# A change to a kernel

A Trainium2 kernel in raw Bass. Each change is traced through the code before it is run; then its result is given, and at the end why.

## The inputs

From the reference program:

~~~python
D_MODEL = 1024
BATCH = 1
SEQ = 128
DEPTH = 2
DEC_BATCH = 1
DEC_SEQ = 256
PAST_LEN = 128
F32 = jnp.float32
NEG = -1e30
GRID_W = 64
HEAD_DIM = 64
SCALE = HEAD_DIM ** -0.5
ROPE_BASE = 10000.0
EPS = 1e-6
HG_HEADS = 4
HG_DK = 64
HG_DV = 64
HG_W = HG_HEADS * HG_DK
HG_CHUNK = 16
WIN_HEADS = 6
WIN_KV = 2
WIN = 128
POOL_GROUPS = 4
POOL_GC = 64
POOL_W = POOL_GROUPS * POOL_GC
POOL_SIZES = (2, 4, 8, 16)
NA_HEADS = 4
NA_KH = 8
NA_KW = 16
NA_QW = 16
NA_SPAN = NA_QW + NA_KW
QBLK = 128
N_BRANCH = 4
BRANCH_W = (HG_W, WIN_HEADS * HEAD_DIM, POOL_W, NA_HEADS * HEAD_DIM)
MIX_W = sum(BRANCH_W)
IN_SIZES = (HG_W, HG_W, HG_W, HG_W, HG_W,
            WIN_HEADS * HEAD_DIM, WIN_KV * HEAD_DIM, WIN_KV * HEAD_DIM,
            POOL_W,
            NA_HEADS * HEAD_DIM, NA_HEADS * HEAD_DIM, NA_HEADS * HEAD_DIM)
IN_COLS = sum(IN_SIZES)
N_EXPERTS = 32
TOP_K = 4
D_EXPERT = 256
D_SHARED = 256
ROUTED_SCALE = 2.5
MOE_BLK = 128
~~~

The reference program's inputs, by name, type and shape:

~~~text
x_prompt: float32 [1, 128, 1024]
x_sample: float32 [1, 256, 1024]
cache_win_k: float32 [1, 2, 128, 2, 64]
cache_win_v: float32 [1, 2, 128, 2, 64]
cache_na_k: float32 [1, 2, 128, 4, 64]
cache_na_v: float32 [1, 2, 128, 4, 64]
state_hgrn: float32 [1, 2, 2, 4, 64, 64]
c: float32 [1, 1024]
c_ctx: float32 [1024]
w_mod: float32 [2, 1024, 6144]
b_mod: float32 [2, 6144]
norm1_g: float32 [2, 1024]
norm2_g: float32 [2, 1024]
w_in: float32 [2, 1024, 2944]
w_mgate: float32 [2, 1024, 4096]
b_mgate: float32 [2, 4096]
hg_lb: float32 [2, 2, 256]
hg_onorm: float32 [2, 64]
win_qn: float32 [2, 64]
win_kn: float32 [2, 64]
win_sink: float32 [2, 6]
pool_w: float32 [2, 4, 64, 64]
pool_scale: float32 [2, 256]
na_qn: float32 [2, 64]
na_kn: float32 [2, 64]
na_rpb: float32 [2, 4, 15, 31]
w_branch: float32 [2, 1152, 1024]
w_out: float32 [2, 1024, 1024]
w_router: float32 [2, 1024, 32]
b_router: float32 [2, 32]
w_eg: float32 [2, 32, 1024, 256]
w_eu: float32 [2, 32, 1024, 256]
w_ed: float32 [2, 32, 256, 1024]
w_sg: float32 [2, 1024, 256]
w_su: float32 [2, 1024, 256]
w_sd: float32 [2, 256, 1024]
~~~

## The kernel

This version passes the check below. Parts that the changes do not touch are left out, as marked.

~~~python
import concourse.bass as bass
from concourse import mybir
from contextlib import ExitStack
F32 = mybir.dt.float32
ALU = mybir.AluOpType
ACT = mybir.ActivationFunctionType
AX = mybir.AxisListType
P = 128
D = 1024
KC = D // P
T = 384
NT = T // P
# ... lines 13 to 17 left out
CH = 16
TC = P // CH
NCH = T // CH
NH = 10
NE = 32
# ... lines 23 to 27 left out
DSLOT = 2 * D
HB = P // 2
# ... lines 30 to 32 left out
NBANK = 4
PADU = 416
# ... lines 35 to 43 left out
CN = {}
# ... lines 45 to 53 left out
class Cursor:
    def __init__(self, order):
        self.order, self.at = order, 0
    def next(self):
        i = self.order[self.at]
        self.at = (self.at + 1) % len(self.order)
        return i
    def restart(self, order=None):
        self.at = 0
        if order is not None:
            self.order = order
FULL = 8
EXTRA = 18
PAIR_KINDS = "fhhfh" * 3 + "fhhh"
def expert_plan():
    jobs, unit_of = [], [0] * NE
    full, half = 0, FULL
# ... lines 71 to 83 left out
JOBS, UNIT_OF = expert_plan()
NPAIR = len(PAIR_KINDS)
NSTAT = 2 * NPAIR
NU = NSTAT + 2 * (1 + EXTRA)
NUX = NU + 2
LOOP_PAIR = 9
DEEP = 5
LOOP_JOB = sum(units[0] < 2 * LOOP_PAIR for _, units in JOBS)
SHARED = T // HB
# ... lines 93 to 97 left out
def job_down(x):
    return (1 + x + (x >= LOOP_JOB)) % 4
# ... lines 100 to 108 left out
BRANCH_CHUNKS = ((0, 1), (2, 3, 4), (5, 6), (7, 8))
# ... lines 110 to 117 stand in the diff
        order, held = [], {}
        def take(name):
            held[name] = free.pop(0)
            order.append(held[name])
        def give(name):
            free.append(held.pop(name))
        def passing(n):
# ... lines 125 to 131 stand in the diff
                    take("branch")
                if u % 4 == 0:
                    take("gate")
                if u % 4 == 3:
# ... lines 136 to 154 stand in the diff
        [(1, 1024, 128), (1, 1152, 128), (0, 1280, 256)],
# ... lines 156 to 158 left out
GROUPS = [(b, tr, c0, n, t) for b, groups in enumerate(PROJ) for tr, c0, n in groups
# ... lines 160 to 166 left out
def build(nc, A, O):
    ctx = ExitStack()
    with ctx:
        def sb(name, shape):
            return ctx.enter_context(nc.sbuf_tensor(name, shape, F32))
        def sem(name):
            return ctx.enter_context(nc.semaphore(name))
# ... lines 174 to 180 left out
        mod_rows = sb("mod_rows", [P, 512])
        uT = sb("uT", [P, 2, PADU])
# ... lines 183 to 191 left out
        mT = sb("mT", [P, DEPTH, 6, KC, 2])
# ... lines 193 to 198 stand in the diff
        small = sb("small", [P, 64])
# ... lines 200 to 222 left out
        row_index = ib("row_index", [P, NUX // 2], I32)
# ... lines 224 to 229 left out
        sum_d = [nc.dram_tensor(f"expert_sums{b}", [2 * T, D // 2], F32, kind="Internal").ap() for b in range(2)]
# ... lines 231 to 246 left out
        QE, KE, QX, L, C, DD = (ar(2, T) for _ in range(6))
        S = ar(2, SROW, HD)
        kdN = ar(NT, 256)
        VX = ar(4, TC * HD)
# ... lines 251 to 265 left out
        gb = [con[:, CN["first"][0] + T * k:CN["first"][0] + T * k + T] for k in range(2)]
# ... lines 267 to 273 left out
        aT = [ar(P), ar(P)]
        hN = ar(NT, D)
        XG = [ar(D), ar(D)] + [hN[:, t, :] for t in range(NT)]
# ... lines 277 to 288 left out
        dslots = [nat_flat[:, 0:DSLOT], nat_flat[:, DSLOT:2 * DSLOT], dslot_arena,
                  hT[:, :, :].rearrange("p a b -> p (a b)")[:, 0:DSLOT]]
# ... lines 291 to 296 stand in the diff
        def c_(name):
            return con[:, CN[name][0]:CN[name][1]]
        def s_(name):
            return sm[:, SM[name][0]:SM[name][1]]
        ident = c_("ident")
        vfull = [sem(f"vfull{i}") for i in range(NBANK)]
        vfree = [sem(f"vfree{i}") for i in range(NBANK)]
        afull = [sem(f"afull{i}") for i in range(NBANK)]
        afree = [sem(f"afree{i}") for i in range(NBANK)]
# ... lines 306 to 308 left out
        params_in = sem("params_in")
        mod_rows_ready = sem("mod_rows_ready")
        h_scaled = sem("h_scaled")
        late_params_in = sem("late_params_in")
        con_in = sem("constants_in")
        shift_known = sem("shift_of_the_first_norm_known")
# ... lines 315 to 326 left out
        f_ready = sem("f_ready")
        logf_ready = sem("logf_ready")
# ... lines 329 to 363 left out
        at_ready = sem("at_ready")
# ... lines 365 to 370 left out
        jobs_sp, jobs_pool, jobs_pe, jobs_act = (sem(f"job_count_ready_{e}") for e in ("sp", "pool", "pe", "act"))
        dloaded = [sem(f"down_slot_loaded{i}") for i in range(4)]
        dfreed = [sem(f"down_slot_freed{i}") for i in range(4)]
# ... lines 374 to 383 left out
        rows_out = [sem(f"rows_gathered{i}") for i in range(DEEP)]
        sums_out = [sem(f"sums_added{i}") for i in range(2)]
        sums_zeroed = sem("second_sums_zeroed")
        acc_added = sem("both_sums_added")
        table_ready = sem("table_ready")
        xg_free = sem("xg_free")
# ... lines 390 to 397 stand in the diff
        def head_scales(eng, ops, k):
# ... lines 399 to 412 left out
        def _(sp):
            cur = Cursor(SLOTS[0])
            def load(parts, s=None):
                s = cur.next() if s is None else s
# ... lines 417 to 422 stand in the diff
                    return A[name][bass.ds(l, 1)].rearrange("l a b -> (l a) b")
# ... lines 424 to 432 stand in the diff
                    two, nb = PASSES[p], u // 4
                    if u % 8 == 0:
                        def rows(s):
# ... lines 436 to 448 left out
                for p in range(2):
                    for u in range(UNITS):
                        if u % 4 == 0:
                            branch_and_gate(p, u)
                        if p == 0 and u == EARLY_UNITS - 1:
                            sp.wait_ge(bias_wanted, 1).then_inc(bias_wanted, -1)
                            for h in range(4):
                                for t in range(2):
                                    for r2 in range(2):
                                        src = A["rpb"][bass.ds(l, 1), h, :]
                                        ap = bass.AP(tensor=src.tensor, offset=src.offset + (4 + 2 * t + r2) * 31 - 48,
# ... lines 460 to 471 stand in the diff
                    return x.rearrange("p (i w) -> p i w", w=PIECE)
                load(lambda s: [(in_pieces(s[:, :]), pieces(A["w_shared_up"][bass.ds(l, 1)]))])
                def load_down(i, src):
                    sp.wait_ge(dfreed[i], 1).then_inc(dfreed[i], -1)
                    sp.dma_start(in_pieces(dslots[i]), src).then_inc(dloaded[i], 16)
                sp.wait_ge(attention_done, 1).then_inc(attention_done, -1)
                sp.wait_ge(kv_stored, 64).then_inc(kv_stored, -64)
# ... lines 479 to 482 left out
                sp.wait_ge(experts_ranked, 1).then_inc(experts_ranked, -1)
                for x, (r, _) in enumerate(JOBS):
                    if x == LOOP_JOB:
                        sp.wait_ge(jobs_sp, 1).then_inc(jobs_sp, -1)
                        with sp.Fori(0, job_rounds(sp)) as j:
                            load(lambda s: [(in_pieces(s[:, :]), expert("w_up", bass.ds(j + NE, 1)))], loop_slot(l))
                            load_down(LOOP_DOWN, expert("w_down", bass.ds(j + NE, 1)))
                    load(lambda s: [(in_pieces(s[:, :]), expert("w_up", slice(r, r + 1)))], job_slot(l, x))
# ... lines 491 to 496 stand in the diff
        @block.gpsimd
        def _(pool):
# ... lines 499 to 505 left out
            def add(index, b, out):
                pool.wait_ge(yj_ready, 1).then_inc(yj_ready, -1)
                pool.indirect_dma_start(sum_d[b], bass.IndirectOffsetOnAxis(ap=index.bitcast(U32), axis=0), Y[b], None,
# ... lines 509 to 515 stand in the diff
                u = uT[:, :, :]
# ... lines 517 to 541 left out
                pool.sem_inc(na_ready_act, 1)
# ... lines 543 to 551 left out
                for q in range(DEEP):
# ... lines 553 to 559 stand in the diff
                        nc.gpsimd.tensor_copy(sum_now[:, :], sum_index[:, NSTAT:NSTAT + 2])
                        pool.drain()
                        gather_late(late_first_out)
                    if u == 2 * LOOP_PAIR:
                        pool.wait_ge(late_first_out, 16 * (l + 1))
                        pool.sem_inc(late_rows_in[l], 1)
                        with pool.Fori(0, job_rounds(pool)) as j:
# ... lines 567 to 569 left out
                            pool.sem_inc(yj_free[1], 1)
# ... lines 571 to 577 left out
                    if u % 2 == 0 and u // 2 + DEEP < NPAIR:
                        q = u // 2 + DEEP
                        gather(row_index[:, q:q + 1], q % DEEP, rows_out[q % DEEP])
                    if u > 0 and u != 2 * LOOP_PAIR:
# ... lines 582 to 589 stand in the diff
            release = []
            def mm(out, lhsT, rhs, start, stop, last=False):
                i = nc.tensor.matmul(out, lhsT, rhs, start=start, stop=stop, skip_group_check=True)
                if release and not last:
                    i.then_inc(release.pop(0), 1)
                return i
            def group(ring, body):
                b = ring.next()
                banks, full, free = (vb, vfull, vfree) if ring is v else (ab, afull, afree)
                pe.wait_ge(free[b], 1).then_inc(free[b], -1)
                last = body(banks[b])
                last.then_inc(full[b], 1)
# ... lines 602 to 616 left out
            def trans(bank, blocks):
                for k, x in enumerate(blocks):
                    last = nc.tensor.transpose(bank[:, P * k:P * k + P], x, ident)
                return last
# ... lines 621 to 639 left out
            def down(b, w, full=vfull[2:]):
                pe.wait_ge(at_ready, 1).then_inc(at_ready, -1)
                pe.wait_ge(vfree[2 + b], 1).then_inc(vfree[2 + b], -1)
                for i in range(2):
                    for k in range(2):
                        last = mm(vb[2 + b][HB * k:HB * k + HB, :], aT[b][:, HB * i:HB * i + HB],
                                  w[:, D * i + 512 * k:D * i + 512 * k + 512], i == 0, i == 1, i == 1)
                last.then_inc(full[b], 1)
# ... lines 648 to 650 left out
            for i in range(4):
                pe.sem_inc(dfreed[i], 1)
            for s in range(NSLOT):
# ... lines 654 to 660 stand in the diff
                        for c in range(KC):
                            q = 32 * (c % 4)
                            last = mm(o[q:q + 32, :], scT[:, c, :], wview(w)[:, c, :], c < 4, c >= 4, c == KC - 1)
# ... lines 664 to 674 stand in the diff
                def project(i):
# ... lines 676 to 689 left out
                    if i + 1 == len(GROUPS) or GROUPS[i + 1][0] != b:
# ... lines 691 to 699 stand in the diff
                for r in range(2):
# ... lines 701 to 711 left out
                            def ds(o):
                                for h2 in range(2):
                                    h = 2 * pr + h2
                                    last = mm(o[64 * h2:64 * h2 + 64, :], kdN[:, t, 64 * h:64 * h + 64], VX[:, h, :],
                                              True, True)
                                return last
# ... lines 718 to 807 left out
                gated(PASSES[0], EARLY_UNITS)
# ... lines 809 to 815 stand in the diff
                    group(a, lambda o: trans(o, [sP[i % 2][:, P * k:P * k + P] for k in range(4)]))
# ... lines 817 to 823 stand in the diff
                        q = slice(op, op + 64)
                        mm(o[q, 0:P], nat[:, 0, vcol:vcol + 64], pT[i % 2][:, 0, :], True, True)
                        for t in (1, 2):
                            k0 = 1 + 3 * (t - 1)
                            last = run(o[q, P * t:P * t + P],
                                       [(nat[:, 1, vcol:vcol + 64], pT[i % 2][:, k0, :]),
                                        (nat[:, 2, vcol:vcol + 64], pT[i % 2][:, k0 + 1, :]),
                                        (vc[:, ccol:ccol + 64], pT[i % 2][:, k0 + 2, :])])
# ... lines 832 to 846 stand in the diff
                for c in range(KC):
                    group(v, lambda o: run(o[:, 0:T], [(wview(wo[k // 4][1], 4)[:, k % 4, c:D:KC], merged[:, k, :])
# ... lines 849 to 863 stand in the diff
                        run(o[:, NE * t:NE * t + NE],
                            [(c_("ones"), chosen[:, u, :]) for u in range(t)] + [(c_("before"), chosen[:, t, :])])
# ... lines 866 to 868 left out
                def down_slot(i):
                    pe.wait_ge(dloaded[i], 16).then_inc(dloaded[i], -16)
# ... lines 871 to 908 left out
                def unit_down(u, i, first, last):
                    if first:
                        pe.wait_ge(dloaded[i], 16).then_inc(dloaded[i], -16)
                    down(u % 2, dslots[i])
                    if last:
                        release.append(dfreed[i])
                def late_jobs():
                    pe.wait_ge(jobs_pe, 1).then_inc(jobs_pe, -1)
                    with pe.Fori(0, job_rounds(pe)):
# ... lines 918 to 927 left out
                        pe.wait_ge(dloaded[LOOP_DOWN], 16).then_inc(dloaded[LOOP_DOWN], -16)
# ... lines 929 to 932 left out
                before = None
                for x, (_, units) in enumerate(JOBS):
                    if x == LOOP_JOB:
                        unit_down(*before)
                        before = None
                        flush()
                        late_jobs()
# ... lines 940 to 946 stand in the diff
                                rows_gathered(u // 2 + 1)
# ... lines 948 to 959 stand in the diff
            f = nc.scalar.activation
            def empty(body):
                b = a.next()
                act.wait_ge(afull[b], 1).then_inc(afull[b], -1)
                body(ab[b]).then_inc(afree[b], 1)
            def tell(s):
                act.drain().then_inc(s, 1)
            for b in range(NBANK):
                act.sem_inc(afree[b], 1)
# ... lines 969 to 971 left out
            act.dma_start(bm[:, :, :].rearrange("p a b -> p (a b)"), A["bm"]).then_inc(params_in, 16)
# ... lines 973 to 976 left out
            for l in range(DEPTH):
                a.restart()
                act.dma_start(sm[:, :], A["sm"][bass.ds(l, 1)].rearrange("l p n -> (l p) n")).then_inc(params_in, 16)
                def late_params():
                    for dst, name in ((kcT[:, :, :].rearrange("p a b -> p (a b)"), "kcT"),
                                      (vc[:, :], "vc"), (s0[:, :, :].rearrange("p a b -> p (a b)"), "s0"),
                                      (poolw[:, :, :].rearrange("p a b -> p (a b)"), "poolw")):
                        act.dma_start(dst, A[name][bass.ds(l, 1)].rearrange("l p n -> (l p) n"))\
                            .then_inc(late_params_in, 16)
                    act.dma_start(wr[:, :, :], A["w_router"][bass.ds(l, 1)].rearrange("l (p c) n -> (l p) c n", c=KC))\
                        .then_inc(late_params_in, 16)
# ... lines 988 to 996 left out
                def shift(k):
                    for c in range(KC):
# ... lines 999 to 1019 stand in the diff
                tell(gates_in)
                def projected(i):
                    _, tr, c0, n, t = GROUPS[i]
# ... lines 1023 to 1090 left out
                for i in range(NH):
# ... lines 1092 to 1094 left out
                    act.sem_inc(s_free, 1)
                    if i + 1 < NH:
# ... lines 1097 to 1103 stand in the diff
                        act.wait_ge(fin_stored, 16).then_inc(fin_stored, -16)
                    empty(lambda o: f(yT[op:op + 64, yc, :], o[op:op + 64, 0:T], ACT.Copy))
# ... lines 1106 to 1115 stand in the diff
                for t in range(NT):
                    for g in range(2):
# ... lines 1118 to 1123 stand in the diff
                    return f(si[b], vb[b][:, 0:P], ACT.Silu)
# ... lines 1125 to 1162 left out
                for u in range(NSTAT):
                    if u == 2 * LOOP_PAIR:
                        late_jobs()
                    silus(u % 2).then_inc(si_ready, 1)
# ... lines 1167 to 1178 stand in the diff
            vec = nc.vector
            def settle():
                dve.drain()
            def tell(s):
                dve.drain().then_inc(s, 1)
            def empty(body):
                b = v.next()
                dve.wait_ge(vfull[b], 1).then_inc(vfull[b], -1)
                body(vb[b]).then_inc(vfree[b], 1)
            for b in range(NBANK):
                dve.sem_inc(vfree[b], 1)
            for b in range(2):
                dve.sem_inc(gb_free, 1)
            vec.memset(scT[:, :, :], 0.0)
            tell(scT_cleared)
            for b in range(2):
                dve.sem_inc(yj_free[b], 1)
            for b in range(DEEP):
                dve.sem_inc(xg_free, 1)
            dve.wait_ge(start_in, 32).then_inc(start_in, -32)
# ... lines 1199 to 1233 stand in the diff
                        at = 4 * (b % 2)
                        return vec.tensor_tensor(mT[:, lm, b // 2, at:at + 4, :], o[:, 0:8].rearrange("p (n x) -> p n x", x=2),
                                                 bias, ALU.add)
                    empty(add)
# ... lines 1238 to 1245 left out
                def norm(k):
                    for c in range(KC):
                        for g, (t0, t1) in enumerate(((0, P), (P, T))):
                            last = vec.scalar_tensor_tensor(hT[:, c, t0:t1], xT[:, c, t0:t1], modA[:, k, c, g:g + 1],
                                                            rstd[:, t0:t1], ALU.mult, ALU.mult)
# ... lines 1251 to 1270 stand in the diff
                tot = small[:, 0:48]
                for r in range(2):
# ... lines 1273 to 1276 left out
                    dve.wait_ge(logf_ready, 1).then_inc(logf_ready, -1)
                    vec.tensor_scalar(sig[r][:, :, :], sig[r][:, :, :], -1.0, 1.0, ALU.mult, ALU.add)
                    vec.tensor_tensor_scan(flat(C), c_("first"), flat(L), 0.0, ALU.mult, ALU.add)
# ... lines 1280 to 1444 left out
                for i in range(NH):
# ... lines 1446 to 1477 stand in the diff
                vec.tensor_tensor(sbr[:, :, 0:NE], sc[:, :, :], s_("brout").unsqueeze(1).to_broadcast([P, NT, NE]), ALU.add)
# ... lines 1479 to 1485 left out
                    vec.match_replace(rep[:, t, :], top8[:, t, :], sbr[:, t, :], -3e38)
# ... lines 1487 to 1492 stand in the diff
                settle()
# ... lines 1494 to 1498 left out
                dve.wait_ge(vfull[b], 1).then_inc(vfull[b], -1)
# ... lines 1500 to 1503 left out
                vec.scalar_tensor_tensor(key, cnt, float(NE), c_("jobs")[:, 0:NE], ALU.mult, ALU.subtract)
# ... lines 1505 to 1509 left out
                vec.tensor_tensor(at_rank, along(rank), across(c_("jobs")[:, 0:NE]), ALU.is_equal)
# ... lines 1511 to 1601 left out
                def out_rows(b, dst):
                    dve.wait_ge(vfull[2 + b], 1).then_inc(vfull[2 + b], -1)
                    vec.tensor_copy(dst, vb[2 + b][:, :]).then_inc(vfree[2 + b], 1)
                def unit_rows(b):
                    dve.wait_ge(yj_free[b], 1).then_inc(yj_free[b], -1)
                    out_rows(b, Y[b])
                    tell(yj_ready)
# ... lines 1609 to 1625 left out
                for u in range(NSTAT):
                    if u == 2 * LOOP_PAIR:
                        unit_rows((u - 1) % 2)
                        with dve.Fori(0, job_rounds(dve)) as j:
                            for b in range(2):
                                weighted(b, unit_gate[:, bass.ds(2 * j + (NSTAT + b), 1)])
# ... lines 1632 to 1645 stand in the diff
def constants():
# ... lines 1647 to 1693 left out
def kernel(**inputs):
# ... lines 1695 to 1743 left out
    for k, arr in h.items():
        arr = np.ascontiguousarray(arr)
        arrays["in_" + k] = arr
        A[k] = nc.dram_tensor("in_" + k, arr.shape, mybir.dt.from_np(arr.dtype), kind="ExternalInput").ap()
# ... lines 1748 to 1757 left out
~~~

## The check

Each version is built for the chip and then run in the instruction-level simulator with its race detector on. The run must end, and the outputs must be finite and agree with the reference within bounds. A version can fail by a data race, a semaphore race, a deadlock, NaN or inf, wrong values, a read of memory that it has not written, or a refusal by the build. The simulator fills memory that was never written with NaN and refuses most reads of bytes that still belong to an earlier tile.

## Change 1, to the kernel above

~~~diff
--- before.py
+++ after.py
@@ -110,8 +110,12 @@
 PASSES = ((2, 0), (1, 3))
 UNITS = 2 * KC
 EARLY_UNITS = 6
-MODS = [(0, b) for b in range(4, 12)] + [(1, b) for b in (2, 3, 0, 1) + tuple(range(4, 12))]
-NMOD1 = len(MODS) - NH
+START_MODS = [(0, b) for b in (2, 3, 0, 1)]
+ATT_MODS = [[(0, b) for b in range(4, 11)], [(1, b) for b in range(6, 10)]]
+GAP_MODS = [[(0, 11), (1, 2)], [(1, 10), (1, 11)]]
+TOP_MODS = [(1, 3)]
+TAIL_MODS = [(1, 0), (1, 1)]
+NORM_MODS = [(1, 4), (1, 5)]
 def slot_plan():
     free, slots, jobs = list(range(NSLOT)), [], []
     for l in range(DEPTH):
@@ -125,7 +129,7 @@
             for _ in range(n):
                 take("once")
                 give("once")
-        passing(6 + 4 * (l == 0))
+        passing(6 + (len(START_MODS) if l == 0 else len(TAIL_MODS) + len(NORM_MODS)))
         for p in range(2):
             for u in range(UNITS):
                 if u % 8 == 0:
@@ -136,19 +140,18 @@
                     give("gate")
                 if u % 8 == 7:
                     give("branch")
-                if l == 0 and mod_after(p, u) is not None:
-                    passing(len(mod_after(p, u)))
+                if mod_after(l, p, u) is not None:
+                    passing(1)
         take("out0"), take("out1"), give("out0"), give("out1")
+        passing(len(GAP_MODS[l]) + (len(TOP_MODS) if l == 0 else 0))
         take("shared")
         slots.append(order)
         jobs.append(free + [held["shared"]])
         free = list(jobs[-1])
     return slots, jobs
-def mod_after(p, u):
-    if p == 0:
-        i = u - EARLY_UNITS - 1
-        return None if i < 0 else (i, i + 1) if u == UNITS - 1 else (i,)
-    return (NH + u,) if u < NMOD1 else None
+def mod_after(l, p, u):
+    i = u - EARLY_UNITS - 1
+    return i if p == 0 and 0 <= i < len(ATT_MODS[l]) else None
 SLOTS, JOB_SLOTS = slot_plan()
 PROJ = [[(1, 0, 128), (1, 128, 128), (1, 256, 128), (1, 384, 128)],
         [(1, 512, 128), (1, 640, 128), (0, 768, 256)],
@@ -193,6 +196,8 @@
         bm = sb("bm", [P, DEPTH, 96])
         modA = sb("modA", [P, 2, KC, 2])
         rstd = sig[1][:, 0, :]
+        uT_flat = uT[:, :, :].rearrange("p a b -> p (a b)")
+        mod_pair = [mod_rows[:, :], uT_flat[:, 0:512]]
         lb = sb("lb", [P, DEPTH, 4])
         lbw = sb("lbw", [P, 8, 4])
         lbl = sb("lbl", [P, 2, 4])
@@ -291,6 +296,10 @@
         acc_flat = yT[:, 0:8, :].rearrange("p a b -> p (a b)")
         acc = acc_flat.rearrange("p (t n) -> p t n", n=D)
         acc_second = merged_flat.rearrange("p (t n) -> p t n", n=D)
+        acc_now = [sum_d[b].rearrange("(k t p) n -> t p k n", k=2, p=P) for b in range(2)]
+        Ylast = XG[(NPAIR - 1 - DEEP + 1) % DEEP].rearrange("p (k n) -> p k n", k=2)
+        last_hot = gb[0]
+        last_token = small[:, 60:61]
         Ysh = acc_flat.rearrange("p (t n) -> p t n", n=D // 2)
         vb = [ctx.enter_context(nc.psum_tensor(f"vb{i}", [P, 512], F32)) for i in range(NBANK)]
         ab = [ctx.enter_context(nc.psum_tensor(f"ab{i}", [P, 512], F32)) for i in range(NBANK)]
@@ -390,8 +399,9 @@
         xt_ready = sem("xt_ready")
         yj_ready = sem("job_output_ready")
         yj_free = [sem(f"job_output_free{i}") for i in range(2)]
-        routed_done = sem("routed_done")
-        acc_in = sem("acc_in")
+        routed_done = [sem(f"first_sums_complete_{e}") for e in ("sp", "act")]
+        last_rows_ready = sem("rows_of_the_last_pair_ready")
+        acc_in = [sem(f"sums_of_tokens_in{t}") for t in range(NT)]
         y_ready = sem("y_ready")
         y_stored = sem("y_stored")
         block = ctx.enter_context(nc.Block())
@@ -417,6 +427,10 @@
                 sp.wait_ge(freed[s], 1).then_inc(freed[s], -1)
                 for dst, src in parts(slots[s]):
                     sp.dma_start(dst, src).then_inc(loaded[s], 32 // len(parts(slots[s])))
+            def sums_back():
+                sp.wait_ge(routed_done[0], 1).then_inc(routed_done[0], -1)
+                for t in range(NT):
+                    sp.dma_start(acc[:, t, :].rearrange("p (k n) -> p k n", k=2), acc_now[0][t]).then_inc(acc_in[t], 16)
             for l in range(DEPTH):
                 cur.restart(SLOTS[l])
                 def layer(name, l=l):
@@ -424,9 +438,15 @@
                 def columns(name, b, w=512, l=l):
                     load(lambda s: [(s[:, 0:KC * w].rearrange("p (c n) -> p c n", c=KC),
                                      layer(name, l).rearrange("(p c) n -> p c n", c=KC)[:, :, 512 * b:512 * b + w])])
+                def mods(which):
+                    for lm, b in which:
+                        columns("w_mod", b, l=lm)
                 if l == 0:
-                    for b in (2, 3, 0, 1):
-                        columns("w_mod", b)
+                    mods(START_MODS)
+                else:
+                    mods(TAIL_MODS)
+                    sums_back()
+                    mods(NORM_MODS)
                 for b in range(6):
                     columns("w_in", b, min(512, 2944 - 512 * b))
                 def branch_and_gate(p, u):
@@ -460,12 +480,14 @@
                                                      ap=[[1, 64], [31, 4], [1, 64]])
                                         sp.dma_start(raw[64 * r2:64 * r2 + 64, 2 * h + t, :]
                                                      .rearrange("p (a b) -> p a b", b=64), ap).then_inc(bias_in, 16)
-                        if l == 0 and mod_after(p, u):
-                            for i in mod_after(p, u):
-                                columns("w_mod", MODS[i][1], l=MODS[i][0])
+                        if mod_after(l, p, u) is not None:
+                            mods([ATT_MODS[l][mod_after(l, p, u)]])
                 for half in range(2):
                     load(lambda s: [(s[:, :].rearrange("p (c n) -> p c n", c=4),
                                      layer("w_out")[512 * half:512 * half + 512, :].rearrange("(c p) n -> p c n", c=4))])
+                mods(GAP_MODS[l])
+                if l == 0:
+                    mods(TOP_MODS)
                 def pieces(x):
                     return x.rearrange("l i p w -> (l p) i w")
                 def in_pieces(x):
@@ -491,6 +513,7 @@
                     if x == 2:
                         sp.wait_ge(h_read, 1).then_inc(h_read, -1)
                     load_down(job_down(x), expert("w_down", slice(r, r + 1)))
+            sums_back()
             sp.wait_ge(y_ready, 1).then_inc(y_ready, -1)
             sp.dma_start(O["yT"], xT[:, :, :]).then_inc(y_stored, 16)
             sp.wait_ge(y_stored, 16)
@@ -509,7 +532,7 @@
                                         bounds_check=2 * T - 1, oob_is_err=False, compute_op=ALU.add).then_inc(out, 16)
             for l in range(DEPTH):
                 def added(u):
-                    pool.wait_ge(sums_out[u % 2], 16 * (NSTAT // 2 * l + u // 2 + 1))
+                    pool.wait_ge(sums_out[u % 2], 16 * ((NSTAT // 2 - 1) * l + u // 2 + 1))
                     pool.sem_inc(yj_free[u % 2], 1)
                 pool.wait_ge(pooled_in, 1).then_inc(pooled_in, -1)
                 inv = c_("inv").rearrange("p (a b) -> p a b", b=PADU)
@@ -553,7 +576,7 @@
                     gather(row_index[:, q:q + 1], q, rows_out[q])
                 pool.wait_ge(shared_stored, 32).then_inc(shared_stored, -32)
                 pool.wait_ge(sums_zeroed, 16).then_inc(sums_zeroed, -16)
-                for u in range(NSTAT):
+                for u in range(NSTAT - 2):
                     if u == 2 * (LOOP_PAIR - 2):
                         pool.wait_ge(jobs_pool, 1).then_inc(jobs_pool, -1)
                         nc.gpsimd.tensor_copy(row_now[:, :], row_index[:, NPAIR:NPAIR + 1])
@@ -582,8 +605,9 @@
                         added(u - 1)
                     if u == 2 * LOOP_PAIR - 1:
                         added(u)
-                added(NSTAT - 1)
-                pool.sem_inc(routed_done, 1)
+                added(NSTAT - 3)
+                for e in range(2):
+                    pool.sem_inc(routed_done[e], 1)
         @block.tensor
         def _(pe):
             v, a, sl = Cursor(range(NBANK)), Cursor(range(NBANK)), Cursor(SLOTS[0])
@@ -654,7 +678,7 @@
                 pe.sem_inc(freed[s], 1)
             pe.wait_ge(silu_c_ready, 1).then_inc(silu_c_ready, -1)
             for l in range(DEPTH):
-                v.restart(), a.restart(), sl.restart(SLOTS[l])
+                v.restart(), a.restart()
                 def mod_block():
                     s, w = slot()
                     def block(o):
@@ -664,11 +688,11 @@
                         return last
                     group(a, block)
                     release.append(freed[s])
-                def mod_turned():
+                def mod_turned(rows=mod_rows):
                     pe.wait_ge(mod_rows_ready, 1).then_inc(mod_rows_ready, -1)
                     def fold(o):
                         for n in range(4):
-                            last = mm(o[:, 2 * n:2 * n + 2], mod_rows[:, P * n:P * n + P], c_("fold"), True, True, True)
+                            last = mm(o[:, 2 * n:2 * n + 2], rows[:, P * n:P * n + P], c_("fold"), True, True, True)
                         return last
                     group(v, fold)
                 block_slot = {}
@@ -691,9 +715,14 @@
                         release.append(freed[s])
                 mean_square()
                 if l == 0:
-                    for _ in range(4):
+                    for _ in START_MODS:
                         mod_block()
                         mod_turned()
+                else:
+                    for _ in NORM_MODS:
+                        mod_block()
+                    for k in range(len(NORM_MODS)):
+                        mod_turned(mod_pair[k])
                 for i in range(EARLY):
                     project(i)
                 pe.wait_ge(vproj_done, 1).then_inc(vproj_done, -1)
@@ -809,7 +838,7 @@
                 for i in range(NH):
                     if i + 1 < NH:
                         scores(i + 1)
-                    if l == 0 and i > 0:
+                    if 0 < i <= len(ATT_MODS[l]):
                         mod_turned()
                     vcol, ccol, _, op = head_place(i)[4:]
                     pe.wait_ge(p_ready, 1).then_inc(p_ready, -1)
@@ -817,7 +846,7 @@
                     group(a, lambda o: trans(o, [sP[i % 2][:, P * k:P * k + P] for k in range(4, 7)]))
                     if EARLY_UNITS + 1 + i < UNITS:
                         gated(PASSES[0], EARLY_UNITS + 1 + i)
-                    if l == 0:
+                    if i < len(ATT_MODS[l]):
                         mod_block()
                     pe.wait_ge(pt_ready, 1).then_inc(pt_ready, -1)
                     def pv(o):
@@ -832,15 +861,9 @@
                         return last
                     group(a, pv)
                 pe.drain().then_inc(attention_done, 1)
-                if l == 0:
-                    mod_turned()
                 pe.wait_ge(ya_ready, 1).then_inc(ya_ready, -1)
                 for u in range(UNITS):
                     gated(PASSES[1], u)
-                    if l == 0 and 0 < u <= NMOD1:
-                        mod_turned()
-                    if l == 0 and u < NMOD1:
-                        mod_block()
                 flush()
                 pe.wait_ge(merged_ready, 1).then_inc(merged_ready, -1)
                 wo = [slot(), slot()]
@@ -849,15 +872,23 @@
                                                        for k in range(KC)]))
                 release.extend([freed[wo[0][0]], freed[wo[1][0]]])
                 mean_square()
+                for _ in GAP_MODS[l]:
+                    mod_block()
+                mod_turned(mod_pair[0])
                 def router(o):
                     for t in range(NT):
                         last = run(o[:, NE * t:NE * t + NE], [(hT[:, c, P * t:P * t + P], wr[:, c, :]) for c in range(KC)],
                                    chunks=t == 0)
                     return last
                 group(a, router)
+                mod_turned(mod_pair[1])
                 for t in range(NT):
                     for g in range(2):
                         group(a, lambda o: trans(o, [hT[:, c, P * t:P * t + P] for c in range(4 * g, 4 * g + 4)]))
+                if l == 0:
+                    for _ in TOP_MODS:
+                        mod_block()
+                        mod_turned()
                 pe.wait_ge(chosen_ready, 1).then_inc(chosen_ready, -1)
                 def places(o):
                     for t in range(NT):
@@ -940,7 +971,7 @@
                     for u in units:
                         ends = u == units[0], u == units[-1]
                         unit_up(u, job_slot(l, x), *ends)
-                        if before:
+                        if before and u < NSTAT - 1:
                             unit_down(*before)
                         if u // 2 + 1 < NPAIR:
                             if u % 2 == 0:
@@ -948,12 +979,44 @@
                             turned((u // 2 + 1) % DEEP, u % 2)
                         hidden(u % 2)
                         before = (u, job_down(x)) + ends
-                unit_down(*before)
+                v.restart(), a.restart()
+                if l == 0:
+                    sl.restart(SLOTS[1])
+                    mod_block()
+                def last_pair_down():
+                    pe.wait_ge(at_ready, 2).then_inc(at_ready, -2)
+                    w = [job_down(x) for x in (len(JOBS) - 2, len(JOBS) - 1)]
+                    for b in range(2):
+                        pe.wait_ge(dloaded[w[b]], 16).then_inc(dloaded[w[b]], -16)
+                    for k in range(2):
+                        pe.wait_ge(vfree[2 + k], 1).then_inc(vfree[2 + k], -1)
+                        for i in range(2):
+                            for b in range(2):
+                                last = mm(vb[2 + k][HB * b:HB * b + HB, :], aT[b][:, HB * i:HB * i + HB],
+                                          dslots[w[b]][:, D * i + 512 * k:D * i + 512 * k + 512], i == 0, i == 1, i == 1)
+                        last.then_inc(vfull[2 + k], 1)
+                    release.extend([dfreed[w[0]], dfreed[w[1]]])
+                last_pair_down()
+                if l == 0:
+                    mod_block()
+                    mod_turned(mod_pair[0])
                 flush()
-                pe.wait_ge(acc_added, 1).then_inc(acc_added, -1)
-                v.restart(), a.restart()
-                for c in range(KC):
-                    group(v, lambda o: trans(o, [acc[:, t, c:D:KC] for t in range(NT)]))
+                pe.wait_ge(last_rows_ready, 1).then_inc(last_rows_ready, -1)
+                sums = [(v, v.next()) for _ in range(4)] + [(a, a.next()) for _ in range(4)]
+                for c, (ring, b) in enumerate(sums):
+                    bank, free = (vb[b], vfree[b]) if ring is v else (ab[b], afree[b])
+                    pe.wait_ge(free, 1).then_inc(free, -1)
+                    for k in range(2):
+                        mm(bank[HB * k:HB * k + HB, 0:T], Ylast[:, k, c:D // 2:KC], last_hot, True, False)
+                for c, (ring, b) in enumerate(sums):
+                    bank, full = (vb[b], vfull[b]) if ring is v else (ab[b], afull[b])
+                    for t in range(NT):
+                        if c == 0:
+                            pe.wait_ge(acc_added, 1).then_inc(acc_added, -1)
+                        last = mm(bank[:, P * t:P * t + P], acc[:, t, c:D:KC], ident, False, t == NT - 1)
+                    last.then_inc(full, 1)
+                if l == 0:
+                    mod_turned(mod_pair[1])
         @block.scalar
         def _(act):
             a = Cursor(range(NBANK))
@@ -999,21 +1062,25 @@
                         act.wait_ge(h_scaled, 1).then_inc(h_scaled, -1)
                         f(hT[:, c, 0:P], hT[:, c, 0:P], ACT.Identity, bias=mT[:, l, 3 * k, c, 0:1])
                         f(hT[:, c, P:T], hT[:, c, P:T], ACT.Identity, bias=mT[:, l, 3 * k, c, 1:2]).then_inc(h_ready, 1)
+                def mod_row(rows=mod_rows[:, :]):
+                    empty(lambda o: f(rows, o[:, :], ACT.Copy))
+                    tell(mod_rows_ready)
                 squares()
                 root()
-                act.wait_ge(f_ready, 1).then_inc(f_ready, -1)
-                f(lbw[:, 1:3, :], lbw[:, 1:3, :], ACT.Exp).then_inc(logf_ready, 1)
-                def mod_row():
-                    empty(lambda o: f(mod_rows[:, :], o[:, :], ACT.Copy))
-                    tell(mod_rows_ready)
                 if l == 0:
-                    for _ in range(4):
+                    act.wait_ge(f_ready, 1).then_inc(f_ready, -1)
+                    f(lbw[:, 1:3, :], lbw[:, 1:3, :], ACT.Exp).then_inc(logf_ready, 1)
+                    for _ in START_MODS:
                         mod_row()
+                else:
+                    for k in range(len(NORM_MODS)):
+                        mod_row(mod_pair[k])
+                act.wait_ge(shift_known, 1).then_inc(shift_known, -1)
+                shift(0)
+                if l == 0:
                     act.dma_start(con[:, CNA:CNW], A["con"][:, CNA:CNW]).then_inc(con_in, 16)
                     late_params()
                 act.dma_start(sum_d[1], A["zeros"]).then_inc(sums_zeroed, 16)
-                act.wait_ge(shift_known, 1).then_inc(shift_known, -1)
-                shift(0)
                 for dst, fn in ((qT, ACT.Copy), (sig[0], ACT.Sigmoid), (sig[1], ACT.Sigmoid)):
                     for pr in range(2):
                         empty(lambda o: f(dst[:, pr, :], o[:, 0:T], fn))
@@ -1097,7 +1164,7 @@
                         exps(i + 1)
                     if EARLY_UNITS + 1 + i < UNITS:
                         gates(PASSES[0], EARLY_UNITS + 1 + i)
-                    if l == 0:
+                    if i < len(ATT_MODS[l]):
                         mod_row()
                     yc, op = head_place(i)[6:]
                     if i == 6:
@@ -1106,10 +1173,10 @@
                 tell(ya_ready)
                 for u in range(UNITS):
                     gates(PASSES[1], u)
-                    if l == 0 and u < NMOD1:
-                        mod_row()
                 squares()
                 root()
+                for k in range(len(GAP_MODS[l])):
+                    mod_row(mod_pair[k])
                 shift(1)
                 empty(lambda o: f(sc[:, :, :], o[:, 0:NT * NE].rearrange("p (a b) -> p a b", b=NE), ACT.Sigmoid))
                 tell(sc_ready)
@@ -1118,6 +1185,9 @@
                         empty(lambda o: f(hN[:, t, 512 * g:512 * g + 512], o[:, :], ACT.Copy))
                 act.drain()
                 act.dma_start(h2_d.rearrange("(t p) n -> p t n", p=P), hN[:, :, :]).then_inc(h2_stored, 16)
+                if l == 0:
+                    for _ in TOP_MODS:
+                        mod_row()
                 a.restart()
                 def silus(b):
                     act.wait_ge(hid_full[b], 1).then_inc(hid_full[b], -1)
@@ -1167,12 +1237,14 @@
                     if u // 2 + 1 < NPAIR:
                         turned((u // 2 + 1) % 2, u % 2)
                     transposed(u % 2)
-                act.wait_ge(routed_done, 1).then_inc(routed_done, -1)
-                for k in range(2):
-                    for dst, src in zip((acc, acc_second), sum_d):
-                        act.dma_start(dst[:, :, 512 * k:512 * k + 512],
-                                      src[T * k:T * k + T, :].rearrange("(t p) n -> p t n", p=P)).then_inc(acc_in, 16)
                 a.restart()
+                act.wait_ge(routed_done[1], 1).then_inc(routed_done[1], -1)
+                for t in range(NT):
+                    act.dma_start(acc_second[:, t, :].rearrange("p (k n) -> p k n", k=2), acc_now[1][t])\
+                        .then_inc(acc_in[t], 16)
+                if l == 0:
+                    for k in range(len(TAIL_MODS)):
+                        mod_row(mod_pair[k])
         @block.vector
         def _(dve):
             v = Cursor(range(NBANK))
@@ -1199,35 +1271,28 @@
             dve.drain().then_inc(x_ready, KC)
             for l in range(DEPTH):
                 v.restart()
-                vec.memset(uT[:, :, :], 0.0)
-                if l > 0:
-                    vec.memset(c_("first"), 1.0)
+                dve.wait_ge(params_in, 32 if l == 0 else 16).then_inc(params_in, -32 if l == 0 else -16)
+                if l == 0:
+                    lbr = s_("lb").rearrange("p (a b) -> p a b", b=4)
+                    mx, e0, e1, su, c1, lbv = (lbw[:, k, :] for k in range(6))
+                    vec.tensor_tensor(mx, lbr[:, 0, :], lbr[:, 1, :], ALU.max)
                     settle()
-                    vec.memset(c_("first")[:, 0:2 * T:CH], 0.0)
-                dve.wait_ge(params_in, 32 if l == 0 else 16).then_inc(params_in, -32 if l == 0 else -16)
-                lbr = s_("lb").rearrange("p (a b) -> p a b", b=4)
-                mx, e0, e1, su, c1, lbv = (lbw[:, k, :] for k in range(6))
-                vec.tensor_tensor(mx, lbr[:, 0, :], lbr[:, 1, :], ALU.max)
-                settle()
-                vec.tensor_tensor(e0, lbr[:, 0, :], mx, ALU.subtract)
-                vec.tensor_tensor(e1, lbr[:, 1, :], mx, ALU.subtract)
-                tell(f_ready)
-                dve.wait_ge(logf_ready, 1).then_inc(logf_ready, -1)
-                vec.tensor_tensor(su, lbw[:, 1, :], lbw[:, 2, :], ALU.add)
-                settle()
-                vec.reciprocal(c1, su)
-                settle()
-                vec.tensor_tensor(e0, e0, c1, ALU.mult)
-                vec.tensor_tensor(e1, e1, c1, ALU.mult)
-                settle()
-                vec.tensor_tensor(su, e0, e1, ALU.add)
-                settle()
-                vec.tensor_tensor(lb[:, 1, :], su, e0, ALU.subtract)
-                vec.tensor_tensor(lb[:, 0, :], e0, e0, ALU.subtract)
-                settle()
-                vec.tensor_copy(lbl[:, 0, :], lb[:, bass.ds(l, 1), :].rearrange("p a b -> p (a b)"))
-                settle()
-                vec.tensor_scalar(lbl[:, 1, :], lbl[:, 0, :], -1.0, 1.0, ALU.mult, ALU.add)
+                    vec.tensor_tensor(e0, lbr[:, 0, :], mx, ALU.subtract)
+                    vec.tensor_tensor(e1, lbr[:, 1, :], mx, ALU.subtract)
+                    tell(f_ready)
+                    dve.wait_ge(logf_ready, 1).then_inc(logf_ready, -1)
+                    vec.tensor_tensor(su, lbw[:, 1, :], lbw[:, 2, :], ALU.add)
+                    settle()
+                    vec.reciprocal(c1, su)
+                    settle()
+                    vec.tensor_tensor(e0, e0, c1, ALU.mult)
+                    vec.tensor_tensor(e1, e1, c1, ALU.mult)
+                    settle()
+                    vec.tensor_tensor(su, e0, e1, ALU.add)
+                    settle()
+                    vec.tensor_tensor(lb[:, 1, :], su, e0, ALU.subtract)
+                    vec.tensor_tensor(lb[:, 0, :], e0, e0, ALU.subtract)
+                    settle()
                 def modulated(lm, b):
                     def add(o):
                         bias = bm[:, lm, 8 * b:8 * b + 8].rearrange("p (a g) -> p a g", g=2)
@@ -1251,20 +1316,31 @@
                         last.then_inc(h_scaled, 1)
                 inverse_root()
                 if l == 0:
-                    modulated(0, 2)
-                    modulated(0, 3)
+                    modulated(*START_MODS[0])
+                    modulated(*START_MODS[1])
                 scales(0)
                 settle()
                 norm(0)
                 if l == 0:
-                    modulated(0, 0)
-                    modulated(0, 1)
-                    dve.wait_ge(con_in, 16)
+                    modulated(*START_MODS[2])
+                    modulated(*START_MODS[3])
                 tell(shift_known)
-                dve.wait_ge(late_params_in, 80).then_inc(late_params_in, -80)
+                if l > 0:
+                    for m in NORM_MODS:
+                        modulated(*m)
+                    vec.memset(c_("first"), 1.0)
+                    settle()
+                    vec.memset(c_("first")[:, 0:2 * T:CH], 0.0)
+                vec.memset(uT[:, :, :], 0.0)
+                vec.tensor_copy(lbl[:, 0, :], lb[:, bass.ds(l, 1), :].rearrange("p a b -> p (a b)"))
+                settle()
+                vec.tensor_scalar(lbl[:, 1, :], lbl[:, 0, :], -1.0, 1.0, ALU.mult, ALU.add)
                 for t in range(NT):
                     empty(lambda o: vec.tensor_copy(nat[:, t, 0:256], o[:, 0:256]))
                 tell(vproj_done)
+                if l == 0:
+                    dve.wait_ge(con_in, 16)
+                dve.wait_ge(late_params_in, 80).then_inc(late_params_in, -80)
                 dve.wait_ge(gates_in, 1).then_inc(gates_in, -1)
                 chunked = lambda x: x.rearrange("p a (c n) -> p (a c) n", n=CH)
                 flat = lambda x: x.rearrange("p a n -> p (a n)")
@@ -1446,32 +1522,29 @@
                     if i + 1 < NH:
                         scaled(i + 1)
                         normalised(i + 1)
-                    if l == 0 and i > 0:
-                        modulated(*MODS[i - 1])
+                    if 0 < i <= len(ATT_MODS[l]):
+                        modulated(*ATT_MODS[l][i - 1])
                     if EARLY_UNITS + 1 + i < UNITS:
                         gated(0, EARLY_UNITS + 1 + i)
                 dve.wait_ge(s_free, 1).then_inc(s_free, -1)
                 dve.wait_ge(s_free, 1).then_inc(s_free, -1)
-                if l == 0:
-                    modulated(*MODS[NH - 1])
                 for u in range(UNITS):
                     gated(1, u)
-                    if l == 0 and 0 < u <= NMOD1:
-                        modulated(*MODS[NH + u - 1])
                 tell(merged_ready)
                 scales(1)
-                def residual(s):
+                def residual(s, take=empty):
                     for c in range(KC):
                         def add(o):
                             vec.scalar_tensor_tensor(xT[:, c, 0:P], o[:, 0:P], mT[:, l, s, c, 0:1], xT[:, c, 0:P],
                                                      ALU.mult, ALU.add)
                             return vec.scalar_tensor_tensor(xT[:, c, P:T], o[:, P:T], mT[:, l, s, c, 1:2], xT[:, c, P:T],
                                                             ALU.mult, ALU.add)
-                        empty(add)
+                        take(add)
                         tell(x_ready)
                 residual(2)
                 inverse_root()
                 norm(1)
+                modulated(*GAP_MODS[l][0])
                 vec.memset(sbr[:, :, :], NEG)
                 settle()
                 dve.wait_ge(sc_ready, 1).then_inc(sc_ready, -1)
@@ -1487,6 +1560,10 @@
                 settle()
                 vec.tensor_scalar(chosen[:, :, :], rep[:, :, 0:NE], -2e30, None, ALU.is_lt)
                 tell(chosen_ready)
+                modulated(*GAP_MODS[l][1])
+                if l == 0:
+                    for m in TOP_MODS:
+                        modulated(*m)
                 vec.scalar_tensor_tensor(gate[:, :, :], rep[:, :, 0:NE], -2e30, sc[:, :, :], ALU.is_lt, ALU.mult)
                 settle()
                 vec.reduce_sum(small[:, 48:51], gate[:, :, :], axis=AX.X)
@@ -1632,14 +1709,37 @@
                             for b in range(2):
                                 unit_rows(b)
                     weighted(u % 2, unit_gate[:, u:u + 1])
-                    if u > 0 and u != 2 * LOOP_PAIR:
+                    if u > 0 and u != 2 * LOOP_PAIR and u < NSTAT - 1:
                         unit_rows((u - 1) % 2)
-                unit_rows((NSTAT - 1) % 2)
                 v.restart()
-                dve.wait_ge(acc_in, 64).then_inc(acc_in, -64)
-                vec.tensor_tensor(acc[:, :, :], acc[:, :, :], acc_second[:, :, :], ALU.add)
-                tell(acc_added)
-                residual(5)
+                vec.tensor_copy(last_token, row_index[:, NPAIR - 1:NPAIR])
+                settle()
+                for t in range(SHARED):
+                    vec.tensor_scalar(last_hot[:, HB * t:HB * t + HB], c_("jobs")[:, 0:HB], last_token, -float(HB * t),
+                                      ALU.subtract, ALU.is_equal)
+                for k in range(2):
+                    out_rows(k, Ylast[:, k, :])
+                tell(last_rows_ready)
+                if l == 0:
+                    modulated(*TAIL_MODS[0])
+                for t in range(NT):
+                    dve.wait_ge(acc_in[t], 32).then_inc(acc_in[t], -32)
+                    vec.tensor_tensor(acc[:, t, :], acc[:, t, :], acc_second[:, t, :], ALU.add)
+                    tell(acc_added)
+                spare = Cursor(range(NBANK))
+                for _ in TAIL_MODS if l == 0 else ():
+                    spare.next()
+                left = list(range(KC))
+                def take_sum(add):
+                    c = left.pop(0)
+                    if c < KC // 2:
+                        return empty(add)
+                    b = spare.next()
+                    dve.wait_ge(afull[b], 1).then_inc(afull[b], -1)
+                    add(ab[b]).then_inc(afree[b], 1)
+                residual(5, take_sum)
+                if l == 0:
+                    modulated(*TAIL_MODS[1])
             tell(y_ready)
 _OUTS = [("yT", (P, KC, T)), ("wk", (DEPTH, P, 128)), ("wv", (DEPTH, P, 128)), ("nk", (DEPTH, P, 256)),
          ("nv", (DEPTH, P, 256)), ("fin", (DEPTH, P, 256))]
~~~

### Trace

1. The hunks in order.
- Mod block lists replace `MODS`; `slot_plan` and `mod_after` follow them.
- New views: `mod_pair` (second half in `uT`), `acc_now`, `Ylast`, `last_hot`, `last_token`.
- `routed_done` becomes two semaphores, `acc_in` three; `last_rows_ready` is new.
- SP: `mods`, `sums_back`, and new load places.
- Pool: unit loop to NSTAT-2, new `added` count.
- PE: mod blocks moved, `last_pair_down`, sums accumulated in 8 banks.
- ACT: mod rows moved, the second constants load after `shift(0)`, `acc_second` loads per t.
- DVE: `lb` only in layer 0; `uT` memset, `con_in` and `late_params_in` waits moved later; `take_sum` at the tail.

2. Is each modulation ready before use? Chunk b fills mT[.., b//2]. Layer 0: START gives 0..3 and ATT gives 4..10, so `scales(1)` (8,9), `shift(1)` (6,7) and `residual(2)` (4,5) are served. GAP gives 11 before `residual(5)`. Layer 1: (1,2) in GAP, (1,3) in TOP, (1,0),(1,1) in TAIL, (1,4),(1,5) in NORM before `residual(2)`, 6..9 in ATT, and 10,11 in GAP. All 24 blocks appear once.

3. Do slot orders agree? Layer 0 opens with 4+6 and layer 1 with 2+2+6, and `passing` counts 10 both times. In attention SP loads block i after unit 7+i; PE calls `gated(.., 7+i)` and then `mod_block`. First i=0 at u=7, last i=6 at u=13; layer 1 ends at i=3. Turning runs for i=1..7 (1..4) on PE and DVE alike. After the out slots come 2 GAP blocks plus, in layer 0, 1 TOP, then shared, in all three places. At the tail PE restarts on `SLOTS[1]`, takes two, does not restart at the layer top, and takes two more.

4. Could the first tail `mod_block` wait for a slot whose release is still pending? `release` pops on a non-last mm, and the last up weights' slot may be pending then. It hangs only if `SLOTS[1][0]` is that slot. `job_slot` and NSLOT are left out, so nothing printed shows it.

5. Unit counts. PAIR_KINDS has 19 letters, so NPAIR=19 and NSTAT=38. DVE calls `unit_rows(u-1)` for u=1..36, giving units 0..35; Pool adds u=0..35. `added(35)` waits 16*(18*l+18), matching 18 adds per parity per layer. Each `yj_free` returns to 1. PE at u=36 does down 35, at u=37 skips down 36, then waits `at_ready` 2, both from ACT. The last letter is h, so the two last jobs hold one unit each, and two separate `dloaded` waits fit.

6. `last_pair_down` writes vb[2+k], partitions 64b..64b+63. Start on b=0 clears quadrants 0,1 and on b=1 quadrants 2,3, so neither clears the other; the Trainium skill's PSUM page puts the clear at bank by written quadrant. DVE frees of units 34 and 35 open banks 2 and 3. `Ylast` is XG[14%5=4], last gathered for pair 14; pairs 15..18 use 0..3. DVE writes it after vfull of a PE matmul later than pair 14's transposes.

7. The sum. `last_hot[p, 64t+j]` is 1 where j - token = -64t, assuming `jobs` counts up from 0, as its use as rank numbers suggests. Matmul output partition 64k+m holds feature 512k+8m+c; the identity product of `acc[:, t, c:D:KC]` puts 8m+c at partition m, and m=64 gives 512+c, so they match. The starts cover columns 0:384 on quadrants 0,1 and 2,3, so bits are set and `start=False` adds. `acc_added` is told three times and waited three times.

8. Rings at the tail. Layer 0 PE: v takes 0 for the first turn, sums take v 1,2,3,0 and a 2,3,0,1, then the second turn takes v 1. DVE: `modulated` 0, four sums 1,2,3,0, spare 2,3,0,1, `modulated` 1. Can ACT steal DVE's `afull`? ACT next empties an a bank in layer 1 after eight `x_ready` waits, the last told after DVE consumed all. Can DVE steal ACT's? PE fills after `afree[b]`, which ACT gives after its own decrement.

9. `mod_rows` and `uT` reuse. ACT rewrites `mod_rows` only after an `afull` from a block PE issued after the earlier turn; matmuls complete in order. GAP writes `uT` after pass 1, when the pool branch has been merged. Layer 1's `uT` memset follows the NORM `modulated`, which waited for both turns. ACT's own projection into `uT` is ordered by `vproj_done` if its group is past EARLY; the GROUPS tail is left out. `c_("first")` is memset after PE's reads of `last_hot`, since DVE has consumed the results.

10. Moved `con_in` wait. Formerly DVE waited `con_in` before `shift_known`, so ACT and PE inherited it. Now PE passes `vproj_done` without it, and DVE waits before its state work. Who reads the second constants part earlier? Pool reads `c_("inv")` after `pooled_in`; if ACT raises that, nothing printed orders it after `con_in`. The CN split, Pool's first lines and the raiser of `pooled_in` are left out. The wait takes no decrement, so other engines could wait on it too. PE's `poolw`, `kcT` and `vc` are likely read after DVE-fed state work. This stays open.

11. Early loads of `acc` and `acc_second`. `routed_done` follows `added(35)`, so every indirect add has landed. The last pair may still run, using aT (arena), vb and dslots; whether `merged_flat` overlaps any of these is unprinted. The layer 1 zeroing of `sum_d[1]` comes after `shift_known`, which follows the DVE `acc_in` waits.

12. Deadlock over the tail: ACT waits `routed_done[1]`, which needs DVE's unit 35 rows, done at u=36. PE's first turn needs ACT's row, and DVE has not yet blocked on anything PE withholds. SP issues TAIL loads, then `sums_back`. The chain ends.

13. Forecast: the printed counts, rings and layouts agree. The riskiest new access is Pool's `c_("inv")`, with PE's early constants, now that `con_in` is waited later; no printed line proves a race or closes it. The riskiest printed one, ab banks shared by ACT and DVE, is closed by `pe.wait_ge(free, 1)`. A pass is expected, with a data race the next possibility.

Verdict before the run: it passes the check (chance of passing: 63 in 100).

### Result

The version passed the check. It also gave the right result on a Trainium2 chip.

## Why change 1 passed

A near version deadlocked:

~~~text
DeadlockException: Deadlock detected!
simulate(): machine quiescent with 5 timeline(s) still parked — deadlock:
  Core 0: PE waits for SP, SP waits for PE.
  The program has branches, so an instruction said to be still to come may never run.
  Core 0: PE is stuck at I-7169 (EventSemaphore, just before kernel.py:616): slot_loaded0 (Sem116) is 0 and must be >= 32. SP I-1445 (DMACopy, kernel.py:429) would add 32, but comes 3 instructions after I-1442, where SP is stuck; 16 more instructions would add to it.
[cut]
~~~

From that version to this one:

~~~diff
--- before.py
+++ after.py
@@ -679,5 +679,5 @@
             pe.wait_ge(silu_c_ready, 1).then_inc(silu_c_ready, -1)
             for l in range(DEPTH):
-                v.restart(), a.restart(), sl.restart(SLOTS[l])
+                v.restart(), a.restart()
                 def mod_block():
                     s, w = slot()
@@ -982,4 +982,5 @@
                 v.restart(), a.restart()
                 if l == 0:
+                    sl.restart(SLOTS[1])
                     mod_block()
                 def last_pair_down():
~~~

The easiest place to break is the slot order across the layer boundary. SP restarts on `SLOTS[1]` and then loads `TAIL_MODS`, `NORM_MODS` and `w_in`. PE must take them in that order, although it takes the two tail blocks at the end of layer 0. The line that keeps this is `sl.restart(SLOTS[1])` before the first tail `mod_block()`, with `v.restart(), a.restart()` alone at the layer top. So PE takes two entries in the tail and the next two for `NORM_MODS`, against the 2+2+6 of `passing`.

The near version lacked the tail restart and restarted at the layer top. Its tail blocks came from wherever the `SLOTS[0]` cursor stood, and layer 1 began again at `SLOTS[1]`'s first entry, which SP fills with a tail block. The message fits: PE is stuck with slot_loaded0 at 0, needing 32, while the SP load that would add it comes 3 instructions after the wait where SP is stuck. That SP wait is likely a `freed` wait. Whether PE sat in the tail or at the top of layer 1 is not named.

The deciding rule comes from the code: both engines must walk one slot list from the same entry. The simulator and the chip run both passed.

The trace in hindsight. The forecast was right. Step 3 decided it, stating that PE "restarts on `SLOTS[1]`, takes two, does not restart at the layer top", which is exactly the near version's difference. Recounted: NPAIR 19, NSTAT 38, 36 indirect adds in the static loop or 18 per parity, `Ylast` in entry 4, and the sums of layer 0's tail in banks v 1,2,3,0 and a 2,3,0,1. The result settles step 4's possible hang, and in the simulator no race was found for step 10's `c_("inv")` and moved `con_in` wait or step 11's overlap with `merged_flat`. Steps 4, 10 and 11 met left-out lines. Step 5's one unit per last job, step 7's count in `jobs`, step 8's `x_ready` waits in `squares()` and step 9's `vproj_done` order rested on lines left out.

To carry over. When a change lets one engine consume the next layer's first slots before its layer loop turns, check that its cursor restarts before the first early take and not again at the loop top, and walk both engines' slot orders across the boundary.
